# A change to a kernel

A Trainium2 kernel in raw Bass. Each change is traced through the code before it is run; then its result is given, and at the end why.

## The inputs

From the reference program:

~~~python
D_MODEL = 1024
BATCH = 1
SEQ = 1024
DEPTH = 1
PLE_DIM = 256
GRID_W = 64
H_DIFF = 4
DH_DIFF = 64
DV_DIFF = 2 * DH_DIFF
H_NA = 8
DH_NA = 64
WIN_R = 8
WIN_C = 16
N_BUCKETS = 32
MAX_DIST = 128
Q_BLOCK = 128
W_A = H_DIFF * DV_DIFF
W_B = H_NA * DH_NA
D_MIX = W_A + W_B
SPLITS = (
    2 * H_DIFF * DH_DIFF,
    2 * H_DIFF * DH_DIFF,
    W_A,
    W_A,
    W_B,
    W_B,
    W_B,
    W_B,
)
D_IN = sum(SPLITS)
EPS = 1e-6
NEG = -1e30
_first_inputs = first_inputs
_narrow_inputs = first_inputs
DEPTH_2 = 2
SSM_GROUP = 16
N_GROUPS = D_MODEL // SSM_GROUP
SSM_STATE = 64
DT_MIN = 1e-3
DT_MAX = 1e-1
N_HEADS = 8
QK_NOPE = 128
QK_ROPE = 64
V_HEAD = 128
Q_LORA = 384
KV_LORA = 256
ROPE_THETA = 10000.0
SM_SCALE = (QK_NOPE + QK_ROPE) ** -0.5
NEG_INF = -1e30
D_FF = 4 * D_MODEL
N_A_LAYERS = DEPTH_2 // 2
N_B_LAYERS = DEPTH_2 - N_A_LAYERS
DN_ALPHA = (2 * DEPTH_2) ** 0.25
DN_BETA = (8 * DEPTH_2) ** -0.25
LN_EPS = 1e-5
RMS_EPS = 1e-6
_drawn_inputs = setup_inputs
def setup_inputs(seed=0):
    out = dict(first_inputs(seed))
    for name, value in second_inputs(seed + 1).items():
        if name != "x":
            out[name + "_2"] = value
    return out
def setup_inputs(seed=0):
    import zlib
    import numpy as np
    out = dict(_drawn_inputs(seed))
    spreads = {}
    factors = {'ssm_lam_re_2': 8.0,
     'ssm_lam_im_2': 2.829,
     'ssm_log_dt_2': 2.872,
     'ssm_b_re_2': 3.937,
     'ssm_b_im_2': 3.941,
     'ssm_c_re_2': 4.003,
     'ssm_c_im_2': 3.935,
     'kv_norm_g_2': 8.0,
     'q_norm_g_2': 8.0}
    for name, (base, spread) in spreads.items():
        noise = np.random.default_rng([zlib.crc32(name.encode()), seed]).standard_normal(out[name].shape)
        drawn = base * np.exp(spread * noise) if base else spread * noise
        out[name] = __import__('jax').numpy.asarray(drawn.astype(out[name].dtype))
    for name, factor in factors.items():
        out[name] = (out[name] * factor).astype(out[name].dtype)
    return out
~~~

## The kernel

This version passes the check below. Parts that the changes do not touch are left out, as marked.

~~~python
from contextlib import ExitStack
import numpy as np
import concourse.bass as bass
from concourse import mybir
F32 = mybir.dt.float32
F32R = mybir.dt.float32r
I32 = mybir.dt.int32
ALU = mybir.AluOpType
ACT = mybir.ActivationFunctionType
AX_X = mybir.AxisListType.X
P = 128
SEQ = 1024
D = 1024
NT = SEQ // P
KT = D // P
HALF = 512
CH = 256
# ... lines 18 to 20 left out
NEG = -1e30
H_DIFF, DH = 4, 64
H_NA = 8
GRID_W, WIN_R, WIN_C = 64, 8, 16
LAM_INIT = 0.8 - 0.6
PLE = 256
N_GROUPS, GCH, NST = 64, 16, 64
# ... lines 28 to 45 left out
class Pair:
    def __init__(self, hi, lo):
        self.hi, self.lo = hi, lo
    def at(self, *idx):
        return Pair(self.hi[idx], self.lo[idx])
def f32(ap):
    return ap.bitcast(F32)
def mm3(nc, out, a, b, start, stop):
    nc.tensor.matmul(out, a.hi, b.hi, start=start, stop=False)
    nc.tensor.matmul(out, a.hi, b.lo, start=False, stop=False)
    return nc.tensor.matmul(out, a.lo, b.hi, start=False, stop=stop)
def stay_awake(nc, chip, bank, count, col=0):
    for _ in range(count):
        nc.tensor.matmul(chip.ps[:, bank, col:col + P], chip.ident[:, :], chip.ident[:, :], start=True, stop=True)
class Chip:
    def __init__(self, nc, ctx):
        self.nc, self.ctx, self.count = nc, ctx, 0
        self.ps = ctx.enter_context(nc.psum_tensor("banks", [P, 8, HALF], F32))
        self.held = nc.alloc_semaphore(name="held")
        self.ident = self.at("ident", 206, [P, P])
# ... lines 66 to 68 left out
    def at(self, name, kb, shape, dt=F32):
        self.count += 1
        return self.nc.alloc_sbuf_tensor_at(f"{name}_{self.count}", shape, dt, offset=int(BASE + kb * KB))
    def pair(self, name, kb, shape):
        size = 4 * int(np.prod(shape[1:])) / KB
        return Pair(self.at(name + "_hi", kb, shape, F32R), self.at(name + "_lo", kb + size, shape, F32R))
USED = []
def sems(nc, ctx, prefix, names):
    made = [nc.alloc_semaphore(name=f"{prefix}_{n}") for n in names.split()]
    USED.extend(made)
    return made
# ... lines 80 to 86 left out
class RowNorm:
    def __init__(self, nc, chip, tag, gain, shift, x, dst=None, banks=(4, 5, 6, 7)):
        self.nc, self.chip, self.x, self.dst, self.banks = nc, chip, x, dst, banks
# ... lines 90 to 95 left out
        self.landed, self.stat, self.var, self.cen, self.root, self.scaled, self.done = sems(
            nc, None, tag, "landed stat var cen root scaled done")
        if dst is None:
            self.stored, = sems(nc, None, tag, "stored")
        else:
            self.turned, self.hi, self.lo, self.again = sems(nc, None, tag, "turned hi lo again")
    def load(self, sp):
        for dst, src in zip((self.gtile, self.btile), self.params):
            sp.dma_start(dst[:, :], row_bcast(src)).then_inc(self.landed, 16)
    def centre(self, dve, j, src=None):
        v, x = self.nc.vector, self.x
        src = x[:, j, :] if src is None else src
# ... lines 108 to 111 left out
        for h in range(2):
            v.bn_stats(self.st[:, j % 2, h, :], src[:, h * HALF:(h + 1) * HALF]).then_inc(self.stat, 1)
# ... lines 114 to 167 left out
class Stream:
    def __init__(self, nc, chip, ctx, tag, kb, kt, cols, sources, per=1):
# ... lines 170 to 172 left out
        self.raw = chip.at(tag + "_raw", raw, [P, kt, cols])
# ... lines 174 to 177 left out
        self.landed, self.hi, self.split = sems(nc, ctx, tag, "landed hi split")
        self.begun = False
    def load(self, eng, n, first=False):
        if not first:
            eng.wait_ge(self.split, n)
        for dst, src in self.sources(self.raw, n):
            eng.dma_start(dst, src).then_inc(self.landed, 16)
# ... lines 185 to 215 left out
class InPlaceStream:
    def __init__(self, nc, chip, tag, kbs, kt, cols, sources, per):
# ... lines 218 to 221 left out
        self.landed, self.hi, self.split = sems(nc, None, tag, "landed hi split")
        self.begun = False
    def load(self, eng, n, first=False):
        if not first:
            eng.wait_ge(self.landed, 16 * self.per * n)
        for dst, src in self.sources(self.raws[n % 2], n):
            eng.dma_start(dst, src).then_inc(self.landed, 16)
# ... lines 229 to 235 left out
    def do_split(self, pool, n):
        nc, buf, raw = self.nc, self.bufs[n % 2], self.raws[n % 2]
        pool.wait_ge(self.landed, (n + 1) * (16 * self.per))
        nc.gpsimd.tensor_copy(buf.hi[:, :, :], raw[:, :, :]).then_inc(self.hi, 1)
# ... lines 240 to 256 stand in the diff
        self.yst = chip.pair("ystage", 176, [P, SEQ])
# ... lines 258 to 261 left out
        self.sq = at("qksq", 203.75, [P, 2, 4, DH + 1])
# ... lines 263 to 288 left out
UNITS = [(kind, n) for n in range(4) for kind in "DN"]
# ... lines 290 to 292 left out
def column_block(u):
    kind, n = UNITS[u]
    return n if kind == "D" else H_DIFF + n
def stage_mixers(nc, chip, io, ws, x1, x_rows):
    m = Mixers(nc, chip, io)
# ... lines 298 to 303 stand in the diff
        return sum(kind_of(e) == "D" for e in range(g))
    def grids_before(g):
        return g - dense_before(g)
    def heads_made(u, q):
        return sum(UNITS[e][0] == "N" for e in range(u)) * 2 + q + 1
    def gate_bank(u):
        return 6 if u == NU - 1 else 4
    def out_rows(u, q):
        rows = chip.ps[:, 4, :] if UNITS[u][0] == "D" else m.yu[:, 4 * q:4 * q + 4, :].rearrange("p n i -> p (n i)")
        return rows.rearrange("p (c r) -> p c r", r=NT)
    def token_cols(t, q):
# ... lines 315 to 321 stand in the diff
        (s_xs, s_xe, s_xp, s_xn, s_xt, s_xh, s_xl) = sems(nc, ctx, "mxn", "xs xe xp xn xt xh xl")
        (s_whi, s_split, s_p, s_pe, s_sq, s_red, s_rp, s_qn, s_qt, s_qh, s_ql) = sems(
            nc, ctx, "mxp", "whi split p pe sq red rp qn qt qh ql")
        (s_strip, s_edge, s_mask, s_maskd, s_colm, s_sc, s_add, s_nm, s_exp, s_dn, s_r, s_a, s_t, s_ta, s_td, s_o,
         s_ss, s_var, s_root, s_out) = sems(
            nc, ctx, "mxa", "strip edge mask maskd colm sc add nm exp dn r a t ta td o ss var root out")
        (s_sig, s_gm, s_gate, s_yt, s_yg, s_yh, s_yl, s_yd, s_back, s_x1, s_nr) = sems(
# ... lines 329 to 339 left out
        def columns(c):
            kind, n = UNITS[c // 2]
            first = (0 if kind == "D" else 4 * HALF) + (2 * HALF if c % 2 else 0) + n * P
# ... lines 343 to 355 stand in the diff
            def edges(n):
# ... lines 357 to 360 left out
            def store(u):
                sp.wait_ge(s_yl, 2 * u + 2)
                for n, t in enumerate((m.yst.hi, m.yst.lo)):
                    sp.dma_start(io["s_yt"][column_block(u), n], f32(t[:, :])).then_inc(s_yd, 16)
            def back(u):
                sp.wait_ge(s_yd, 32 * (u + 1))
                for n, t in enumerate((m.yt.hi, m.yt.lo)):
# ... lines 368 to 375 stand in the diff
                sp.dma_start(m.lamv[:, n, :], io[name]).then_inc(s_lam, 16)
            for n, name in enumerate(("q_norm_a", "k_norm_a", "q_norm_b", "k_norm_b")):
# ... lines 378 to 381 left out
            sp.wait_ge(s_pad, 1)
# ... lines 383 to 415 stand in the diff
                back(u)
            store(NU - 2)
            back(NU - 2)
            sp.dma_start(x1[:, :, :], x_rows).then_inc(s_x1, 16)
            sp.wait_ge(s_back, 32 * (NU - 1))
            sp.wait_ge(s_x1, 16)
        @block.gpsimd
# ... lines 423 to 432 stand in the diff
            def row_root(j):
# ... lines 434 to 438 left out
            def head_roots(a):
                pool.wait_ge(s_red, a + 1)
                if a >= 2:
                    pool.wait_ge(s_qn, a - 1)
                nc.gpsimd.tensor_tensor(m.rq[:, a % 2, :], m.ss4[:, a % 2, :], chip.neghalf[:, 0:1].to_broadcast([P, 4]),
                                        ALU.pow).then_inc(s_rp, 1)
# ... lines 445 to 476 left out
            nc.gpsimd.memset(chip.ident[:, :], 0.0).then_inc(s_const, 1)
# ... lines 478 to 483 left out
            nc.gpsimd.memset(m.sq[:, :, :, DH:DH + 1], EPS).then_inc(s_const, 1)
# ... lines 485 to 504 left out
            for n in (0, 2):
                nc.gpsimd.tensor_scalar(m.gains[:, n:n + 1], m.gains[:, n:n + 1], DH ** -0.5, None, ALU.mult).then_inc(s_gs, 1)
            nc.gpsimd.tensor_scalar(m.gsub[:, :], m.gsub[:, :], 1.0 - LAM_INIT, None, ALU.mult).then_inc(s_gs, 1)
            pool.wait_ge(s_gs, 3)
# ... lines 509 to 528 stand in the diff
                        pool.wait_ge(s_out, NT * (NU - 1))
                        ws.do_split(pool, 0, 0)
        @block.tensor
        def _(pe):
            def norm_transposes(j):
# ... lines 534 to 536 left out
                for k in range(KT):
                    last = nc.tensor.transpose(chip.ps[:, 2 * (j % 2) + k // 4, (k % 4) * P:(k % 4 + 1) * P],
                                               m.x[:, j, k * P:k * P + P], chip.ident[:, :])
                    if k % 4 == 3:
                        last.then_inc(s_xt, 1)
# ... lines 542 to 565 stand in the diff
                u, t = g // NT, g % NT
                if t == 0:
                    pe.wait_ge(s_ql, 4 * (u + 1))
                pe.wait_ge(s_add, 2 * g)
                if kind_of(g) == "D":
                    parts = [(h * HALF, HALF, h) for h in range(2)]
                    first = 0
                else:
                    first, n, _ = grid_keys(t)
                    parts = [(0, HALF, 0), (HALF, P, 1)][:1 + (n == 5)]
                for c0, w, h in parts:
                    for n, (q, k) in enumerate(passes):
                        for c in range(2):
                            rows = slice(DH * c, DH * c + DH)
                            last = nc.tensor.matmul(chip.ps[:, 2 * c + h, 0:w], q[rows, 0, t * P:(t + 1) * P],
                                                    k[rows, 1, first * P + c0:first * P + c0 + w], start=n == 0, stop=n == 2)
                            if n == 2 and h == parts[-1][2]:
                                last.then_inc(s_sc, 1)
# ... lines 584 to 588 left out
            def transposes(g):
# ... lines 590 to 602 left out
                else:
                    pe.wait_ge(s_nr, 2 * grids_before(g) + 2)
                    blocks = [(4 + n // 4, n % 4, p[:, n // 4, (n % 4) * P:(n % 4 + 1) * P]) for n in range(8)]
                    if grid_keys(t)[1] == 5:
                        pe.wait_ge(s_out, g)
                        for e in range(2):
                            nc.tensor.transpose(chip.ps[:, 7, e * P:(e + 1) * P], p[:, e, HALF:HALF + P], chip.ident[:, :])
                for bank, n, src in blocks:
                    last = nc.tensor.transpose(chip.ps[:, bank, n * P:(n + 1) * P], src, chip.ident[:, :])
                    if n == 3:
                        last.then_inc(s_t, 1)
            def values(g):
                u, t = g // NT, g % NT
                pe.wait_ge(s_ta, g + 1)
# ... lines 617 to 623 stand in the diff
                                                m.vz[:, u % 2, n, 0:P], start=n == 0, stop=n == 7)
# ... lines 625 to 631 left out
                last.then_inc(s_o, 1)
            def out_transposes(u, q):
                if UNITS[u][0] == "D":
                    pe.wait_ge(s_out, NT * u + 4 * q + 4)
# ... lines 636 to 641 left out
                for n in range(4):
                    src = m.yu[:, 4 * q + n, :] if UNITS[u][0] == "D" else m.vz[:, u % 2, 4 * q + n, P:2 * P]
                    last = nc.tensor.transpose(chip.ps[:, gate_bank(u), n * P:(n + 1) * P], src, chip.ident[:, :])
                last.then_inc(s_yt, 1)
            def keep_going(t, count):
                if t == 0:
                    pe.wait_ge(s_pe, 2 * NT * NU)
                if t == 5:
                    pe.wait_ge(s_yg, heads_made(NU - 1, 0))
                stay_awake(nc, chip, 6, count)
            def begin_output(j):
                if j == 0:
                    pe.wait_ge(s_add, 2 * NT * NU)
                    pe.wait_ge(s_back, 32 * (NU - 1))
# ... lines 656 to 679 left out
            for n in range(NT, 2 * NT):
# ... lines 681 to 686 left out
                if n >= NT + 6:
# ... lines 688 to 708 stand in the diff
                        begin_output(1)
                    if t == 1 and u and UNITS[u - 1][0] == "N":
                        out_transposes(u - 1, 1)
                    if t == 4 and UNITS[u][0] == "N":
# ... lines 713 to 730 left out
        def _(act):
# ... lines 732 to 737 left out
            def norm_hi(j):
                for h in range(2):
                    act.wait_ge(s_xt, 2 * j + h + 1)
# ... lines 741 to 768 stand in the diff
                nc.scalar.activation(m.qk.hi[:, a // 2, (a % 2) * HALF:(a % 2 + 1) * HALF], chip.ps[:, 4 + a % 2, :],
                                     ACT.Copy, scale=gain).then_inc(s_qh, 1)
            def expo(g, c):
                w = SEQ if kind_of(g) == "D" else grid_keys(g % NT)[1] * P
                act.wait_ge(s_nm, 2 * g + c + 1)
                nc.scalar.activation(m.s[:, g % 2, c, 0:w], m.s[:, g % 2, c, 0:w], ACT.Exp, bias=m.mx[:, g % 2, c:c + 1],
                                     accum_out=m.z[:, g % 2, c:c + 1]).then_inc(s_exp, 1)
            def down(g):
                if kind_of(g) == "D":
                    act.wait_ge(s_exp, 2 * g + 1)
                    nc.scalar.activation(m.s[:, g % 2, 0, :], m.s[:, g % 2, 0, :], ACT.Copy, scale=DOWN).then_inc(s_dn, 1)
# ... lines 780 to 789 left out
            def squares(g):
                if kind_of(g) == "D":
                    act.wait_ge(s_o, g + 1)
                    nc.scalar.activation(m.at[:, g % 2, 0:P], chip.ps[:, 7, 0:P], ACT.Square, scale=m.r[:, g % 2, 0:1],
                                         accum_out=m.ss[:, g % 2, :]).then_inc(s_ss, 1)
            def out_hi(u, q):
                if UNITS[u][0] == "D":
                    act.wait_ge(s_yt, 2 * u + q + 1)
# ... lines 798 to 829 left out
            for n in range(NT, 2 * NT):
# ... lines 831 to 834 left out
                if n == NT + 6:
                    expo(0, 0)
                    down(0)
            expo(0, 1)
            expo(1, 0)
            down(1)
# ... lines 841 to 870 stand in the diff
                            out_hi(u, 0)
# ... lines 872 to 879 stand in the diff
                        expo(g + 2, 1)
            out_hi(NU - 1, 1)
        @block.vector
        def _(dve):
# ... lines 884 to 896 left out
            def head_sums(a):
                dve.wait_ge(s_sq, a + 1)
                if a >= 2:
                    dve.wait_ge(s_rp, a - 1)
# ... lines 901 to 908 stand in the diff
                dve.wait_ge(s_qh, 4 * u + a + 1)
# ... lines 910 to 936 left out
            def inverse(g):
                d = 3 * dense_before(g) + (g - dense_before(g))
                dve.wait_ge(s_exp, 2 * g + 2)
                if g >= 2:
                    dve.wait_ge(s_out, g - 1)
# ... lines 942 to 969 left out
            def finish(g):
                u, t = g // NT, g % NT
                if t % 4 == 0 and u:
                    if UNITS[u - 1][0] == "D":
                        dve.wait_ge(s_yt, 2 * (u - 1) + t // 4 + 1)
                    else:
                        dve.wait_ge(s_yl, 2 * (u - 1) + t // 4 + 1)
                if kind_of(g) == "D":
# ... lines 978 to 980 left out
                    nc.vector.scalar_tensor_tensor(m.yu[:, t, :], chip.ps[:, 7, 0:P], m.rs[:, g % 2, 0:1],
                                                   m.vz[:, u % 2, t, P:2 * P], ALU.mult, ALU.mult).then_inc(s_out, 1)
                else:
                    dve.wait_ge(s_o, g + 1)
                    nc.vector.tensor_copy(m.yu[:, t, :], chip.ps[:, 7, 0:P]).then_inc(s_out, 1)
            def gated(u, q):
                if UNITS[u][0] == "N":
                    dve.wait_ge(s_yt, 2 * u + q + 1)
                    dve.wait_ge(s_out, NT * u + 4 * q + 4)
                    rows = m.yu[:, 4 * q:4 * q + 4, :].rearrange("p n i -> p (n i)")
                    nc.vector.tensor_tensor(rows, rows, chip.ps[:, gate_bank(u), :], ALU.mult).then_inc(s_yg, 1)
            def out_lo(u, q):
                dve.wait_ge(s_yh, 2 * u + q + 1)
                pair = (m.yst.hi[:, :], m.yst.lo[:, :]) if u < NU - 1 else (
# ... lines 995 to 1030 left out
            dve.wait_ge(s_cm, 5)
            nc.vector.tensor_copy(chip.lamneg[:, :], chip.ps[:, 7, 0:1]).then_inc(s_v, 1)
# ... lines 1033 to 1052 stand in the diff
                    if dense and g:
# ... lines 1054 to 1056 left out
                    elif kind_of(g + 1) == "N":
# ... lines 1058 to 1069 left out
                    if t == 4:
                        if dense:
# ... lines 1072 to 1080 stand in the diff
                        out_lo(u - 1, 1)
                    if t == 4 and not dense:
                        out_lo(u, 0)
                    if more and t in (5, 6):
# ... lines 1085 to 1098 left out
    for part in range(2):
        a, c = (at[part] if isinstance(at, tuple) else at + size * part for at in (first, third))
        low, last = min(a, c), abs(a - c) // size
# ... lines 1102 to 1113 left out
class Product:
    CHUNKS = D // CH
    WIDE = 2
    def __init__(self, nc, chip, tag, ws, rows, x, x_scale, norm, ready):
        self.nc, self.chip, self.ws, self.rows, self.x, self.x_scale, self.norm = nc, chip, ws, rows, x, x_scale, norm
        self.ready, self.begun = ready, 0
        self.mm, self.added = sems(nc, None, tag, "mm added")
# ... lines 1121 to 1143 left out
    def pe(self, pe):
        ps, norm = self.chip.ps, self.norm
        for n in range(2):
            pe.wait_ge(self.ws.split, n + 1)
            for j in range(NT):
# ... lines 1149 to 1154 left out
                else:
                    self.tile(ps[:, j, 0:CH], n, n, j).then_inc(self.mm, 1)
# ... lines 1157 to 1204 left out
class S5:
    def __init__(self, chip):
        self.chip = chip
        at = chip.at
# ... lines 1209 to 1223 left out
        self.first = at("p_first", -6, [P, S5_PB, CL, GCH])
# ... lines 1225 to 1229 left out
        self.landed, self.made, kept0, kept1, self.summed, self.k = sems(chip.nc, None, "t5", "landed made kept0 kept1 summed k")
# ... lines 1231 to 1244 left out
        rows, shape = slice(b * S5_PB, (b + 1) * S5_PB), [P, S5_PB, CL, GCH]
# ... lines 1246 to 1266 left out
        rows, shape = slice(b * S5_PB, (b + 1) * S5_PB), [P, S5_PB, CL + 1, GCH]
# ... lines 1268 to 1284 left out
def stage_mixer_product(nc, chip, io, ws, yt, x, xt, pt, t, then):
# ... lines 1286 to 1289 left out
    with ExitStack() as ctx:
        s_mm, s_ev, s_tr, s_v, s_e, s_ap, s_bb, s_cc, s_p, s_pn, s_ph, s_pl, s_t, s_hi, s_lo = sems(
# ... lines 1292 to 1303 left out
        def columns(z, j, h):
            return z[:, 4 * h:4 * h + 4, j * P:(j + 1) * P]
        @block.sync
        def _(sp):
            ws.load(sp, 1)
            t.load(sp, io)
            sp.dma_start(pn[:, :, :], p_rows[:, 0:NT // 2, :]).then_inc(s_p, 16)
            ws.load(sp, 2)
            sp.wait_ge(s_pn, 2)
            sp.dma_start(pn[:, :, :], p_rows[:, NT // 2:NT, :]).then_inc(s_p, 16)
# ... lines 1314 to 1334 left out
        def _(pe):
# ... lines 1336 to 1360 left out
            for u in range(narrow):
# ... lines 1362 to 1367 left out
                tile(chip.ps[:, u % 4, 0:CH], n, n, j, blocks).then_inc(s_mm, 1)
                if u == 9:
                    pe.wait_ge(t.landed, 160)
                    for c in range(2):
                        nc.tensor.transpose(chip.ps[:, 4, c * PAIRS:(c + 1) * PAIRS], t.lam_n[c][:, :],
                                            chip.ident[0:PAIRS, 0:PAIRS]).then_inc(s_tr, 1)
# ... lines 1374 to 1406 left out
        def _(act):
            def output_rows(c, n):
                act.wait_ge(s_tr, 3 + 2 * c + n)
                src = chip.ps[:, (5, 6, 7, 4)[2 * c + n], :].rearrange("p (a q c) -> p a q c", q=2, c=GCH)
# ... lines 1411 to 1551 left out
    for _ in range(3):
# ... lines 1553 to 1637 left out
def stage_s5(nc, chip, io, t, x, y, then):
    NB, PB, GB = 8, S5_PB, 8
    n1 = CL + 1
    with ExitStack() as ctx:
        (s_z, s_q, p0_in, p1_in, s_dec, s_pt, s_ptc, s_kt, s_ke, s_tm, s_xb, s_ut, s_uc, s_s, s_h, s_hw, s_y, s_g, s_bb, s_sc,
         s_sr) = sems(nc, ctx, "s5", "z q p0 p1 dec pt ptc kt ke tm xb ut uc s h hw y g bb sc sr")
        s_p = p0_in, p1_in
# ... lines 1645 to 1698 left out
        def _(pe):
# ... lines 1700 to 1707 left out
            def in_matrix(b):
# ... lines 1709 to 1714 left out
                src = t.early[b] if b < 2 else p[b % 2]
# ... lines 1716 to 1921 left out
        for dst, src in self.sources(self.ahead, 0):
# ... lines 1923 to 2057 left out
        self.landed, self.hi, self.split = sems(nc, None, tag, "landed hi split")
    def load(self, sp, n, b, first=False):
# ... lines 2060 to 2063 left out
        buf, raw = self.bufs[b], self.raws[b]
# ... lines 2065 to 2079 left out
        self.raw = chip.at(tag + "_raw", raw, [P, FB // P, D])
# ... lines 2081 to 2083 left out
        self.landed, self.hi, self.split = sems(nc, None, tag, "landed hi split")
# ... lines 2085 to 2125 left out
def stage_mlp(nc, block, chip, tag, product, w1, w2, xt, x, at1, at2, norm, store=None, latent=None, heads=None):
    first = product.norm
# ... lines 2128 to 2591 left out
class Latents:
# ... lines 2593 to 2595 left out
        at = chip.at
        self.nc, self.chip, self.io, self.rows = nc, chip, io, rows
        self.w = [chip.pair("kvp", 96, [P, KT, KV_LORA + ROPE]), chip.pair("qp", 136, [P, KT, Q_LORA])]
        self.raw = [at("kvraw", 106, [P, KT, KV_LORA + ROPE]), at("qraw", 148, [P, KT, Q_LORA])]
# ... lines 2600 to 2674 left out
    def project(self, pe, j):
        for m in range(2):
            width = (KV_LORA + ROPE, Q_LORA)[m]
            if j:
                pe.wait_ge(self.scaled[m], j)
                if m == 0:
                    pe.wait_ge(self.rt_done, 4 * j)
            else:
                pe.wait_ge(self.split, (m + 1) * (KT // 2))
            for k in range(KT):
                last = mm3(self.nc, self.chip.ps[:, 2 + m, 0:width], self.rows.at(slice(None), k, slice(j * P, j * P + P)),
                           self.w[m].at(slice(None), k, slice(None)), k == 0, k == KT - 1)
            last.then_inc(self.made[m], 1)
# ... lines 2688 to 2745 left out
        hi, lo = (self.parts(t, j)[:, 0, :] for t in (self.kropet.hi, self.kropet.lo))
# ... lines 2747 to 2749 left out
    def banked(self, n):
        return self.chip.ps[:, n, :].rearrange("p (j c) -> p j c", j=4)
# ... lines 2752 to 2803 left out
        self.raw = [chip.at("kw", 161, kv), chip.at("qw", 167, q)]
        self.landed, self.hi, self.split = sems(nc, None, "hw", "landed hi split")
# ... lines 2806 to 2809 left out
        for n, at in enumerate((NOPE + 32, NOPE)):
# ... lines 2811 to 2824 left out
        self.w, self.raw = chip.pair("vwp", kb, shape), chip.at("vw", kb + 2, shape)
        self.landed, self.hi, self.split = sems(nc, None, "vw", "landed hi split")
# ... lines 2827 to 2836 left out
    def at(self, k):
        return Pair(*(t[:, k, :, :].rearrange("p a n -> p (a n)") for t in (self.w.hi, self.w.lo)))
def stage_attention(nc, block, chip, io, latent, heads, ot, product):
    KQ, KV = Q_LORA // P, KV_LORA // P
    cqt, kropet, wp = latent.cqt, latent.kropet, heads.w
    with ExitStack() as ctx:
# ... lines 2843 to 2857 left out
        rows = chip.at("rows", 62, [P, 2, VH])
# ... lines 2859 to 2901 left out
        def _(pe):
            pe.sem_inc(s_ol, NT)
            def project(bank, w, rows_of, parts_of, half):
                for k in range(parts_of):
                    last = mm3(nc, chip.ps[:, bank, :], w(k), rows_of.at(slice(None), k, cols(half)), k == 0, k == parts_of - 1)
                return last
# ... lines 2908 to 2929 left out
            def scores(h, t):
                w = (t + 1) * P
                for c0 in range(0, w, HALF):
                    n = min(HALF, w - c0)
                    out = chip.ps[:, 2 * (t % 2) + c0 // HALF, 0:n]
                    own = c0 + n == w
                    mm3(nc, out, qt.at(slice(None), slice(t * P, t * P + P)), kt.at(slice(None), slice(c0, c0 + n)), True, False)
                    nc.tensor.matmul(out, qrt[:, t * P:t * P + P], kropet.hi[:, 0, c0:c0 + n], start=False, stop=False)
                    last = nc.tensor.matmul(out, qrt[:, t * P:t * P + P], kropet.lo[:, 0, c0:c0 + n],
                                            start=False, stop=not own)
                    if own:
                        last = nc.tensor.matmul(out[:, n - P:n], ident_r[:, :], mask_r[:, :], start=False, stop=True)
                last.then_inc(s_sc, 1)
# ... lines 2943 to 3007 left out
        def _(act):
# ... lines 3009 to 3021 left out
            def expo(h, t):
                act.wait_ge(s_nm, h * NT + t + 1)
                nc.scalar.activation(s[:, t % 2, 0:(t + 1) * P], wide(t), ACT.Exp, bias=mx[:, t % 2:t % 2 + 1],
                                     accum_out=z[:, t % 2:t % 2 + 1]).then_inc(s_ex, 1)
# ... lines 3026 to 3121 left out
def build(nc, io):
    with ExitStack() as ctx:
        chip = Chip(nc, ctx)
# ... lines 3125 to 3128 left out
        xt = chip.pair("x1t", 0, [P, KT, SEQ])
# ... lines 3130 to 3147 left out
        after = chip.pair("h2t", 0, [P, KT, SEQ])
# ... lines 3149 to 3163 left out
def shape_constants():
# ... lines 3165 to 3169 left out
    col = np.where((c[None, :] >= start[:, None]) & (c[None, :] < start[:, None] + WIN_C), 0.0, NEG)
# ... lines 3171 to 3179 left out
def kernel(**inputs):
# ... lines 3181 to 3202 left out
    io["s_yt"] = nc.dram_tensor("mixed_transposed", (D // P, 2, P, SEQ), F32, kind="Internal").ap()
# ... lines 3204 to 3209 left out
~~~

## The check

Each version is built for the chip and then run in the instruction-level simulator with its race detector on. The run must end, and the outputs must be finite and agree with the reference within bounds. A version can fail by a data race, a semaphore race, a deadlock, NaN or inf, wrong values, a read of memory that it has not written, or a refusal by the build. The simulator fills memory that was never written with NaN and refuses most reads of bytes that still belong to an earlier tile.

## Change 1, to the kernel above

~~~diff
--- before.py
+++ after.py
@@ -240,17 +240,22 @@
         pool.wait_ge(self.hi, n + 1)
         nc.gpsimd.tensor_tensor(buf.lo[:, :, :], raw[:, :, :], f32(buf.hi[:, :, :]), ALU.subtract).then_inc(self.split, 1)
 class Mixers:
+    LOWS = (-14, 72, 88)
     def __init__(self, nc, chip, io):
         self.nc, self.chip, self.io = nc, chip, io
         at = chip.at
         self.xt = chip.pair("xt", 0, [P, KT, SEQ])
         self.yt = chip.pair("yt", 0, [P, KT, SEQ])
-        self.w = [chip.pair(f"winbuf{b}", 64 + 16 * b, [P, KT, CH]) for b in range(2)]
-        self.raw = at("winraw", 96, [P, KT, CH])
+        self.w = [Pair(at(f"winbuf{b}_hi", 64 + 16 * b, [P, KT, CH], F32R),
+                       at(f"winbuf{b}_lo", self.LOWS[b], [P, KT, CH], F32R)) for b in range(3)]
+        self.raw = [at(f"winraw{b}", self.LOWS[b], [P, KT, CH]) for b in range(3)]
+        self.win_hi = at("winhi_rows", 64, [P, 40, CH], F32R)
+        self.win_lo = at("winlo_rows", self.LOWS[0], [P, 110, CH], F32R)
         self.s = at("scores", 104, [P, 2, 2, SEQ])
         self.at = at("probsT", 120, [P, 2, SEQ])
         self.qk = Pair(at("qkhi", 128, [P, 2, SEQ], F32R), at("qklo", 136, [P, 2, SEQ], F32R))
         self.qkn = at("qkn", 144, [P, NT, CH])
+        self.qkn_odd = at("qkn_odd", -6, [P, NT // 2, CH])
         self.vz = at("vz", 152, [P, 2, NT, CH])
         self.sig = at("zsig", 168, [P, NT, P])
         self.yu = at("yheads", 172, [P, NT, P])
@@ -298,6 +303,34 @@
     NU, STEPS = len(UNITS), NT * len(UNITS)
     x_tok = io["x"].rearrange("(j p) d -> p j d", p=P)
     w_in = io["w_in"].rearrange("(k p) n -> p k n", p=P)
+    ROUNDS = [((0,), j) for j in range(NT)] + [((1,), j) for j in range(4)] + [((1, 2), j) for j in range(4, NT)]
+    for u in range(NU - 1):
+        for t in range(NT):
+            pair = (2 * u + 2, 2 * u + 3) if t < 4 else (2 * u + 3, 2 * u + 4)
+            ROUNDS.append((tuple(c for c in pair if c < 2 * NU), t))
+    TAKEN = [sum(len(cs) for cs, _ in ROUNDS[:r]) for r in range(len(ROUNDS) + 1)]
+    PROLOGUE = 2 * NT
+    def last_round(c):
+        return max(r for r, (cs, _) in enumerate(ROUNDS) if c in cs)
+    def head_tile(a):
+        u, i = a // NT, a % NT
+        return u, (i if u == 0 else (i + 4) % NT)
+    def head_taken(a):
+        u, j = head_tile(a)
+        r, = (r for r, (cs, tile) in enumerate(ROUNDS) if 2 * u in cs and tile == j)
+        return TAKEN[r] + 1 + sorted(ROUNDS[r][0]).index(2 * u)
+    def head_rows(u, j):
+        return m.qkn_odd[:, j - 4, :] if j >= 4 and u % 2 else m.qkn[:, j, :]
+    def chunk_rows(c, k):
+        return m.w[c % 3].at(slice(None), k, slice(None))
+    def pair_rows(cs, k):
+        a, b = sorted(c % 3 for c in cs)
+        hi = m.win_hi[:, 16 * a + k:16 * b + k + 1:16 * (b - a), :]
+        first, last = (Mixers.LOWS[n] - Mixers.LOWS[0] + k for n in (a, b))
+        return Pair(hi, m.win_lo[:, first:last + 1:last - first, :])
+    def banked(cs, c):
+        part = sorted(x % 3 for x in cs).index(c % 3)
+        return chip.ps[:, 6, part * CH:(part + 1) * CH]
     def kind_of(g):
         return UNITS[g // NT][0] if g < STEPS else None
     def dense_before(g):
@@ -315,7 +348,7 @@
         return t.rearrange("p (r c) -> p c r", r=NT)[:, 64 * q:64 * q + 64, :]
     with ExitStack() as ctx:
         s_xin = sems(nc, ctx, "mxx", " ".join(str(j) for j in range(NT)))
-        s_win = sems(nc, ctx, "mxw", "0 1 2 3")
+        s_win = [sems(nc, ctx, f"mxw{b}", "0 1 2 3") for b in range(3)]
         s_sst = sems(nc, ctx, "mxst", "0 1 2 3")
         (s_load, s_const, s_ident, s_pad, s_rpb, s_wide, s_bst, s_gl, s_gs, s_xg, s_v, s_e, s_cm, s_bv, s_sed, s_lam) = sems(
             nc, ctx, "mxc", "load const ident pad rpb wide bst gl gs xg v e cm bv sed lam")
@@ -343,13 +376,15 @@
             return first, first + HALF
         @block.sync
         def _(sp):
-            def weights(piece):
-                c, k = piece // 4, 2 * (piece % 4)
-                if piece >= 4:
-                    sp.wait_ge(s_split, piece - 3)
-                for h, col in enumerate(columns(c)):
-                    sp.dma_start(m.raw[:, k:k + 2, h * P:h * P + P],
-                                 w_in[:, k:k + 2, col:col + P]).then_inc(s_win[piece % 4], 16)
+            def weights(c):
+                if c >= 2 * NU:
+                    return
+                if c >= 3:
+                    sp.wait_ge(s_p, last_round(c - 3) + 1)
+                for piece in range(4):
+                    for h, col in enumerate(columns(c)):
+                        sp.dma_start(m.raw[c % 3][:, 2 * piece:2 * piece + 2, h * P:h * P + P],
+                                     w_in[:, 2 * piece:2 * piece + 2, col:col + P]).then_inc(s_win[c % 3][piece], 16)
             def strips(n):
                 sp.wait_ge(s_sst[n], 16)
                 sp.dma_start(m.strip[:, :], io["s_strip"][n]).then_inc(s_strip, 16)
@@ -368,8 +403,7 @@
                     sp.dma_start(f32(t[:, column_block(u), :]), io["s_yt"][column_block(u), n]).then_inc(s_back, 16)
             sp.dma_start(m.x[:, 0, :], x_tok[:, 0, :]).then_inc(s_xin[0], 16)
             sp.dma_start(m.xgain[:, :], row_bcast(io["norm_g"])).then_inc(s_xg, 16)
-            for piece in range(4):
-                weights(piece)
+            weights(0)
             for j in range(1, NT):
                 sp.dma_start(m.x[:, j, :], x_tok[:, j, :]).then_inc(s_xin[j], 16)
             for n, name in enumerate(("lam_q1", "lam_k1", "lam_q2", "lam_k2")):
@@ -383,33 +417,30 @@
             sp.dma_start(m.wide[:, 48:79], io["na_rpb"].rearrange("a h r c -> (a h r) c")).then_inc(s_rpb, 16)
             sp.wait_ge(s_rpb, 16)
             sp.dma_start(io["s_rpb"], m.wide[:, :]).then_inc(s_wide, 16)
-            for piece in range(4, 8):
-                weights(piece)
+            weights(1)
             sp.wait_ge(s_bv, 4)
             sp.dma_start(io["s_bvec"], m.bvec[:, :]).then_inc(s_bst, 16)
             sp.wait_ge(s_bst, 16)
             spread_strip(sp, 0)
-            for piece in range(8, 12):
-                weights(piece)
+            weights(2)
             strips(0)
+            weights(3)
             sp.wait_ge(s_wide, 16)
             for h in range(H_NA):
                 spread_edges(sp, h)
             for n in range(1, H_DIFF):
                 spread_strip(sp, n)
             for u in range(NU - 1):
-                for t in range(4):
-                    weights(4 * (2 * u + 3) + t)
+                weights(2 * u + 4)
                 if u:
                     store(u - 1)
                 else:
                     edges(0)
+                weights(2 * u + 5)
                 if u < NU - 2:
-                    for t in range(4):
-                        weights(4 * (2 * u + 4) + t)
                     sp.wait_ge(s_add, 2 * (NT * u + NT))
                     (strips if UNITS[u][0] == "D" else edges)(UNITS[u][1] + 1)
-            sp.wait_ge(s_p, 2 * NT * NU)
+            sp.wait_ge(s_p, len(ROUNDS))
             sp.wait_ge(s_split, 8 * NU)
             ws.load(sp, 0, first=True)
             for u in range(NU - 2):
@@ -423,10 +454,8 @@
         def _(pool):
             def split(piece):
                 c, k = piece // 4, 2 * (piece % 4)
-                w, src = m.w[c % 2], m.raw[:, k:k + 2, :]
-                pool.wait_ge(s_win[piece % 4], 32 * (c + 1))
-                if c >= 2:
-                    pool.wait_ge(s_p, NT * (c - 1))
+                w, src = m.w[c % 3], m.raw[c % 3][:, k:k + 2, :]
+                pool.wait_ge(s_win[c % 3][piece % 4], 32 * (c // 3 + 1))
                 nc.gpsimd.tensor_copy(w.hi[:, k:k + 2, :], src).then_inc(s_whi, 1)
                 pool.wait_ge(s_whi, piece + 1)
                 nc.gpsimd.tensor_tensor(w.lo[:, k:k + 2, :], src, f32(w.hi[:, k:k + 2, :]), ALU.subtract).then_inc(s_split, 1)
@@ -509,20 +538,24 @@
             pool.wait_ge(s_colm, 16)
             for piece in range(8, 12):
                 split(piece)
+            head_roots(NT)
+            split(12)
+            head_roots(NT + 1)
+            split(13)
+            split(14)
+            head_roots(NT + 2)
+            split(15)
             for u in range(NU):
                 for t in range(NT):
-                    g = NT * u + t
+                    g, a = NT * u + t, NT * (u + 1) + t + 3
                     if g and kind_of(g - 1) == "D":
                         root(g - 1)
-                    if u < NU - 1 and t < 4:
-                        head_roots(NT * (u + 1) + 2 * t)
+                    if a < NT * NU:
+                        head_roots(a)
                     if t < 2:
                         gate(u, t)
-                    if u < NU - 1:
-                        if 4 * (2 * u + 3) + t < 8 * NU:
-                            split(4 * (2 * u + 3) + t)
-                        if t < 4:
-                            head_roots(NT * (u + 1) + 2 * t + 1)
+                    if 4 * (2 * u + 4) + t < 8 * NU:
+                        split(4 * (2 * u + 4) + t)
                     if UNITS[u][0] == "D" and t in (4, 5):
                         grid_bias(UNITS[u][1], t - 4)
                     if u == NU - 1 and t == 2:
@@ -542,24 +575,27 @@
             def distance_bias(n):
                 nc.tensor.matmul(chip.ps[0:H_DIFF, 4 + n, :], m.table[:, :], m.hot[:, n * HALF:(n + 1) * HALF],
                                  start=True, stop=True).then_inc(s_cm, 1)
-            def project(n):
-                c, j = n // NT, n % NT
-                if j == 0:
-                    pe.wait_ge(s_split, 4 * (c + 1))
-                if c == 0:
+            def project(r):
+                cs, j = ROUNDS[r]
+                if r == 0 or cs != ROUNDS[r - 1][0]:
+                    pe.wait_ge(s_split, 4 * (max(cs) + 1))
+                if cs == (0,):
                     pe.wait_ge(s_xl, 2 * (j + 1))
-                pe.wait_ge(s_pe, n)
-                w = m.w[c % 2]
+                pe.wait_ge(s_pe, TAKEN[r])
+                if len(cs) == 2:
+                    out, rows = chip.ps[:, 6, :].rearrange("p (a n) -> p a n", a=2), pair_rows
+                else:
+                    out, rows = chip.ps[:, 6, 0:CH], lambda cs, k: chunk_rows(cs[0], k)
                 for k in range(KT):
-                    last = mm3(nc, chip.ps[:, 6, 0:CH], m.xt.at(slice(None), k, slice(j * P, j * P + P)),
-                               w.at(slice(None), k, slice(None)), k == 0, k == KT - 1)
+                    last = mm3(nc, out, m.xt.at(slice(None), k, slice(j * P, j * P + P)), rows(cs, k), k == 0, k == KT - 1)
                 last.then_inc(s_p, 1)
             def head_transposes(u, groups):
                 pe.wait_ge(s_qn, NT * (u + 1))
                 for a in groups:
                     for j in range(4):
                         last = nc.tensor.transpose(chip.ps[:, 4 + a % 2, j * P:(j + 1) * P],
-                                                   m.qkn[:, 4 * (a % 2) + j, (a // 2) * P:(a // 2 + 1) * P], chip.ident[:, :])
+                                                   head_rows(u, 4 * (a % 2) + j)[:, (a // 2) * P:(a // 2 + 1) * P],
+                                                   chip.ident[:, :])
                     last.then_inc(s_qt, 1)
             passes = ((m.qk.hi, m.qk.hi), (m.qk.hi, m.qk.lo), (m.qk.lo, m.qk.hi))
             def scores(g):
@@ -617,7 +653,7 @@
                 pe.wait_ge(s_td, g + 1)
                 pe.wait_ge(s_out, g)
                 if t == 0:
-                    pe.wait_ge(s_pe, 2 * NT * (u + 1))
+                    pe.wait_ge(s_pe, TAKEN[PROLOGUE + NT * u])
                 if kind_of(g) == "D":
                     for n in range(8):
                         last = nc.tensor.matmul(chip.ps[:, 7, 0:P], m.at[:, g % 2, n * P:(n + 1) * P],
@@ -688,21 +724,19 @@
                     scores(n - NT - 6)
             for u in range(NU):
                 for t in range(NT):
-                    g, n = NT * u + t, 2 * NT * (u + 1) + 2 * t
+                    g = NT * u + t
                     more = u < NU - 1
-                    if more:
-                        project(n)
-                        if t == 7:
-                            scores(g + 1)
-                    elif t < 7:
+                    if not more and t < 7:
                         keep_going(t, 3)
-                    else:
+                    elif not more:
                         begin_output(0)
                     transposes(g)
                     if t < 6:
                         scores(g + 2)
                     if more:
-                        project(n + 1)
+                        if t == 7:
+                            scores(g + 1)
+                        project(PROLOGUE + g)
                     elif t < 6:
                         keep_going(t, 2)
                     elif t == 7:
@@ -741,28 +775,34 @@
                     nc.scalar.activation(m.xt.hi[:, 4 * h:4 * h + 4, j * P:(j + 1) * P],
                                          chip.ps[:, 2 * (j % 2) + h, :].rearrange("p (k c) -> p k c", k=4),
                                          ACT.Copy).then_inc(s_xh, 1)
-            def taken(n):
-                u, b, j = n // (2 * NT), (n // NT) % 2, n % NT
-                act.wait_ge(s_p, n + 1)
-                src = chip.ps[:, 6, 0:CH]
-                if b:
-                    if u == 0 and j == 0:
-                        act.wait_ge(s_bst, 16)
-                    if u >= 2 and j == 0:
-                        if UNITS[u][0] == "D":
-                            act.wait_ge(s_out, NT * (u - 1))
-                        else:
-                            act.wait_ge(s_yt, 2 * (u - 1))
-                    nc.scalar.activation(m.vz[:, u % 2, j, :], src, ACT.Copy).then_inc(s_pe, 1)
-                    return
-                a = NT * u + j
+            def taken(r):
+                cs, j = ROUNDS[r]
+                act.wait_ge(s_p, r + 1)
+                for c in sorted(cs):
+                    src = banked(cs, c) if len(cs) == 2 else chip.ps[:, 6, 0:CH]
+                    (values_taken if c % 2 else heads_taken)(c // 2, j, src)
+            def values_taken(u, j, src):
+                if u == 0 and j == 0:
+                    act.wait_ge(s_bst, 16)
+                if u >= 2 and j % 4 == 0:
+                    if j == 0:
+                        act.wait_ge(s_o, NT * (u - 1))
+                    if UNITS[u][0] == "D":
+                        act.wait_ge(s_out, NT * (u - 2) + j + 4)
+                    else:
+                        act.wait_ge(s_yt, 2 * (u - 2) + j // 4 + 1)
+                nc.scalar.activation(m.vz[:, u % 2, j, :], src, ACT.Copy).then_inc(s_pe, 1)
+            def heads_taken(u, j, src):
+                a = NT * u + (j if u == 0 else (j + 4) % NT)
                 if a >= 2:
                     act.wait_ge(s_red, a - 1)
                 nc.scalar.activation(m.sq[:, a % 2, :, 0:DH], src.rearrange("p (h d) -> p h d", d=DH), ACT.Square,
                                      scale=DH ** -0.5).then_inc(s_sq, 1)
                 if j == 0 and u:
                     act.wait_ge(s_qt, 4 * u)
-                nc.scalar.activation(m.qkn[:, j, :], src, ACT.Copy).then_inc(s_pe, 1)
+                if j == 4 and u >= 2:
+                    act.wait_ge(s_qt, 4 * (u - 1))
+                nc.scalar.activation(head_rows(u, j), src, ACT.Copy).then_inc(s_pe, 1)
             def head_hi(u, a):
                 gain = m.gains[:, 2 * (UNITS[u][0] == "N") + a // 2:2 * (UNITS[u][0] == "N") + a // 2 + 1]
                 act.wait_ge(s_qt, 4 * u + a + 1)
@@ -841,30 +881,27 @@
             expo(1, 1)
             for u in range(NU):
                 for t in range(NT):
-                    g, n = NT * u + t, 2 * NT * (u + 1) + 2 * t
+                    g = NT * u + t
                     more = u < NU - 1
-                    if more:
-                        taken(n)
                     evacuate(g)
                     if t == 0:
                         act.wait_ge(s_gate, 2 * u)
                         nc.scalar.activation(m.sig[:, :, :], m.vz[:, u % 2, :, P:2 * P], ACT.Sigmoid).then_inc(s_sig, 1)
                     if t < 7:
-                        if more:
-                            taken(n + 1)
                         if t == 1 and u and UNITS[u - 1][0] == "D":
                             out_hi(u - 1, 1)
                         if t == 4 and UNITS[u][0] == "D":
                             out_hi(u, 0)
                         if t < 6:
                             expo(g + 2, 0)
+                            down(g + 2)
+                            expo(g + 2, 1)
+                        if more:
+                            taken(PROLOGUE + g)
                         squares(g)
                         if more and t in (5, 6):
                             head_hi(u + 1, 2 * (t - 5))
                             head_hi(u + 1, 2 * (t - 5) + 1)
-                        if t < 6:
-                            down(g + 2)
-                            expo(g + 2, 1)
                         if t == 1 and u and UNITS[u - 1][0] == "N":
                             out_hi(u - 1, 1)
                         if t == 4 and UNITS[u][0] == "N":
@@ -872,8 +909,8 @@
                     elif more:
                         expo(g + 1, 0)
                         down(g + 1)
-                        taken(n + 1)
                         expo(g + 1, 1)
+                        taken(PROLOGUE + g)
                         squares(g)
                         expo(g + 2, 0)
                         down(g + 2)
@@ -901,8 +938,8 @@
                 nc.vector.reduce_sum(m.ss4[:, a % 2, :], m.sq[:, a % 2, :, :], axis=AX_X).then_inc(s_red, 1)
             def head_scale(a):
                 dve.wait_ge(s_rp, a + 1)
-                dve.wait_ge(s_pe, 2 * NT * (a // NT) + a % NT + 1)
-                t = m.qkn[:, a % NT, :].rearrange("p (h d) -> p h d", d=DH)
+                dve.wait_ge(s_pe, head_taken(a))
+                t = head_rows(*head_tile(a)).rearrange("p (h d) -> p h d", d=DH)
                 nc.vector.tensor_tensor(t, t, m.rq[:, a % 2, :].unsqueeze(2).to_broadcast([P, 4, DH]), ALU.mult).then_inc(s_qn, 1)
             def head_lo(u, a):
                 gain = m.gains[:, 2 * (UNITS[u][0] == "N") + a // 2:2 * (UNITS[u][0] == "N") + a // 2 + 1]
@@ -1033,20 +1070,24 @@
             dve.wait_ge(s_v, 5)
             for a in range(4):
                 head_lo(0, a)
+            head_sums(NT)
+            head_sums(NT + 1)
+            head_scale(NT)
+            head_sums(NT + 2)
+            head_scale(NT + 1)
             biased(0)
+            head_scale(NT + 2)
             combine(0)
             biased(1)
             for u in range(NU):
                 dense = UNITS[u][0] == "D"
                 for t in range(NT):
-                    g, a = NT * u + t, NT * (u + 1) + 2 * t
+                    g, a = NT * u + t, NT * (u + 1) + t + 3
                     more = u < NU - 1
                     if not dense and g and (more or t in (0, 7)):
                         finish(g - 1)
-                    if more and t < 4:
+                    if a < NT * NU:
                         head_sums(a)
-                    if more and 1 <= t <= 4:
-                        head_scale(a - 1)
                     if more and t == 7:
                         biased(g + 1)
                     evacuate(g)
@@ -1072,9 +1113,8 @@
                             out_lo(u, 0)
                         else:
                             gated(u, 0)
-                    if more and t < 4:
+                    if a < NT * NU:
                         head_scale(a)
-                        head_sums(a + 1)
                     if dense:
                         variance(g)
                     if t == 1 and u and dense:
~~~

### Trace

1. Hunks in order.
- `Mixers`: three weight buffers (`hi` at 64, 80, 96 KB; `lo` and `raw` at -14, 72, 88), row views `win_hi` and `win_lo`, and `qkn_odd` at -6.
- Schedule helpers: `ROUNDS`, `TAKEN`, `head_tile`, `pair_rows`, `banked`.
- `s_win` becomes 3 x 4 semaphores.
- Sync: `weights(c)` loads a whole chunk behind `s_p`, in a new order.
- Pool: `split` loses its `s_p` wait. Head roots and splits move.
- PE: `project(r)` does one or two chunks into bank 6. `scores(g + 1)` moves behind `transposes(g)`. The `values` wait changes.
- ACT: `taken(r)` moves behind `expo(g + 2, 1)`. The `vz` reuse waits change, and the `qkn` reuse wait at `j == 4` is new.
- DVE: one head per step, `a = NT * (u + 1) + t + 3`.

2. Addresses. One chunk is 8 x 256 x 4 bytes = 8 KB. The ranges are hi 64–72, 80–88, 96–104 and lo -14–-6, 72–80, 88–96, all disjoint; `scores` starts at 104. `qkn_odd` takes -6 to -2, below `xt` at 0. Whether a left-out tensor sits between -14 and -2 cannot be seen. Raw and lo share bytes, but the subtraction reads raw and writes lo at the same element, after `s_whi`.

3. Views. A row is 1 KB. For slots 0 and 2 with k = 7, `win_hi` takes rows 7 and 39 of 40. `win_lo` offsets are 0, 86 and 102, so the largest row is 109 of 110. The widest step is 102 x 256 = 26112 elements, inside 16 signed bits. The moving operand is 2 x 256 = 512 columns and the output is one 2 KiB bank, within the Trainium skill's PSUM limit. The partition remains dim 0. The bytes are written through `m.w` under other names; `m.yt` is likewise filled through an `f32` view, so producers need not write through the same view.

4. Rounds. 0–7 do chunk 0, 8–11 chunk 1, 12–15 chunks (1, 2) on tiles 4–7. Unit 0 then does (2, 3) on tiles 0–3 and (3, 4) on tiles 4–7. Unit 6 does (14, 15), then (15,) because 16 is filtered. Every chunk gets eight tiles. There are 72 rounds and 128 takings. The final `s_p` wait is 72, and `keep_going` still waits for `s_pe` 128: both match. `TAKEN` has 73 entries, so `TAKEN[PROLOGUE + 56]` exists.

5. Can a load overwrite weights still in use? Chunk 3 waits for `s_p` 8, chunk 4 for 16, chunk 5 for 20, chunk 15 for `last_round(12) + 1` = 60. The last PE read precedes each; PE in turn waited for the split. So the removed pool wait is carried by load, then `s_win`. Slot 0 receives chunks 0, 3, 6: thresholds 32, 64, 96 per piece, each load behind consumption of the previous one, so increments cannot mix.

6. Are splits in order and on time? Pieces 8–11, 12–15, then 16–23 in unit 0, up to 56–63 in unit 5. Round 20 needs `s_split` 20, met by pieces 16–19 at t = 0..3. Round 24 needs 24, met at t = 4..7. Chunk 5's load waits for round 19 (g = 3), and its first split is at g = 4. For unit u the intervening `store(u - 1)` needs `s_yl` 2u, produced near t = 1. `edges(0)` follows chunk 4's wait, which the prologue satisfies. No cycle shows.

7. Heads. `a` of unit 1 onward is taken at g' = a - 12: a = 8..11 in rounds 12–15, a = 12 at g = 0. DVE at g sums a = g + 11, taken at g - 1; ACT's taking then needs `s_red` g + 10, made at g - 2. Prologue: sums 8, 9, scale 8, sums 10, scale 9, scale 10 against roots 8, 9, 10. Root 10 needs `s_qn` 9 from scale 8, which precedes it. Sums 10 needs round 14 from ACT, whose place before `expo(0, 0)` is in left-out lines 831–834. Those lines could form a cycle only if the taking came later.

8. Head rows. Unit 2's tile 4 overwrites unit 0's `qkn[4]` at g = 4 behind `s_qt` 4. Unit 3's tile 4 overwrites `qkn_odd` at g = 12 behind `s_qt` 8, unit 1's transposes. Tile 0 of unit 2 waits for 8. Each is the previous user's count. Unit 7's last scale is a = 63 at g = 52, before its transposes around t = 5.

9. `vz` reuse. Unit 2 tile 0 at g = 8 waits for `s_o` 8 and `s_out` 4; tile 4 waits for `s_out` 8. These cover the `values` reads and the `finish` reads of the tiles replaced. Unit 3 (N) uses `s_yt` 3 and 4, the two transposes of unit 1. They are issued at t = 4 of unit 1 and t = 1 of unit 2, before the takings at t = 0 and t = 4 of unit 2. All can be met.

10. Does moving `scores(g + 1)` at t = 7 make a cycle? DVE runs `biased(8)` before `evacuate(7)`, while PE now runs `transposes(7)` first. Those transposes need earlier combine and evacuation work: `combine(0)` precedes the loop, so `combine(g)` leads iteration g. They do not need evacuation 7. For N, `s_out` g comes from `finish(g - 1)`, placed before `biased`. No cycle is seen.

11. ACT's Sigmoid reads `vz` written by ACT's own `values_taken`. Formerly `project(n)` waited for `s_pe` before `transposes(g)`, so `evacuate(g)` implied the writes had landed. That path is gone: `project` now follows `transposes`. Is another left? Unit 0: round 15 precedes `expo(0, 1)`, whose `s_exp` the DVE consumes before probabilities reach PE. Unit 2: `down(17)` waits for ACT's own `s_exp` from `expo(17, 0)`, issued after taking 15; ScalarE is strict FIFO in the Trainium skill. Odd units rely on `squares(g)` or later steps whose DVE order is left out. Several activations intervene there, but the proof is incomplete. This remains the main race risk.

12. Bank 6. `project` waits for `TAKEN[r]`, so both halves are read before the next round writes the bank. Both chunks share one output and one accumulation group, so no flag clears a sibling sum. Printed users of bank 6 other than `distance_bias` otherwise come in the last unit, behind `s_pe` 128.

13. Weighing. Counts, slots and reuse waits agree. The riskiest new access is the load into `raw[c % 3]`, closed by `sp.wait_ge(s_p, last_round(c - 3) + 1)`. Below it stand the thinner `vz` ordering before Sigmoid and the unseen tenants of -14 to -2 KB. The forecast is a pass, with a race as the likeliest alternative.

Verdict before the run: it passes the check (chance of passing: 71 in 100).

### Result

The version read memory that it had not written, or went out of bounds.

~~~text
RuntimeError: Attempt to read data for sbuf tensor winhi_rows_28_76 (id: 33) accessed memory that's potentially conflicting with
  - winbuf1_hi_21_69 (line 71, 
~~~

## Trying a fix

The message refuses a read through `winhi_rows_28_76` (id 33) because the bytes may still belong to `winbuf1_hi_21_69`. Line 71 is printed with the latter; the rest is cut. The first two-chunk round is `((1, 2), 4)`. At k = 0 its `pair_rows` takes `win_hi` rows 16 and 32; row 16 is at 64 + 16 = 80 KB, the start of `winbuf1_hi`. `split` wrote it through `m.w[1].hi`, so no write ever went through `win_hi`. Correct addresses and semaphores do not transfer ownership; step 3 cleared this wrongly. The change's separate allocations for writing and reading set it off. The low halves have the same slip: `win_lo` is read, `winbuf*_lo` is written. Each buffer must be written and read under one allocation. Making `m.w` slices of both wide tensors mends splits and single-chunk reads together, and keeps 512-column matmuls.

~~~diff
--- before.py
+++ after.py
@@ -247,9 +247,9 @@
         self.xt = chip.pair("xt", 0, [P, KT, SEQ])
         self.yt = chip.pair("yt", 0, [P, KT, SEQ])
-        self.w = [Pair(at(f"winbuf{b}_hi", 64 + 16 * b, [P, KT, CH], F32R),
-                       at(f"winbuf{b}_lo", self.LOWS[b], [P, KT, CH], F32R)) for b in range(3)]
-        self.raw = [at(f"winraw{b}", self.LOWS[b], [P, KT, CH]) for b in range(3)]
         self.win_hi = at("winhi_rows", 64, [P, 40, CH], F32R)
         self.win_lo = at("winlo_rows", self.LOWS[0], [P, 110, CH], F32R)
+        self.w = [Pair(self.win_hi[:, 16 * b:16 * b + KT, :],
+                       self.win_lo[:, self.LOWS[b] - self.LOWS[0]:self.LOWS[b] - self.LOWS[0] + KT, :]) for b in range(3)]
+        self.raw = [at(f"winraw{b}", self.LOWS[b], [P, KT, CH]) for b in range(3)]
         self.s = at("scores", 104, [P, 2, 2, SEQ])
         self.at = at("probsT", 120, [P, 2, SEQ])
~~~

Splits now write the very tensors that both row helpers read. High slices start at rows 0, 16, 32 and low slices at 0, 86, 102; the last ends at row 110, so every address stays as it was. `winraw` still shares bytes with the low rows, each read before its in-place write. The wide allocations enclose `xt` and other buffers, which is safe only if ownership follows accessed bytes. The `vz` ordering, hidden so far, is the other risk. Chance of passing: 62 in 100.

The patched version passed the check.

The pass confirms that one allocation for splits and reads satisfies the check, and that wide tensors enclosing `xt` do not trip it; the patched version was not run on a chip. Every address, instruction and semaphore wait is unchanged, so the patch quiets the ownership check while the program does the same. It gives up nothing of the change. The low-half edit was not tested alone.

## Why change 1 failed

The rule comes from the message and the stated check: most reads of bytes that belong to another tensor are refused. Before the change each half of a buffer was one allocation, made by `chip.pair`, and served both `split` and `project`, so writer and reader shared a name.

The read waits on `s_split` and the addresses are the same, so on a chip the bytes would be the right ones: only the checker objects (not run).

The trace in hindsight. Step 3 went wrong. It saw the fault's exact place, "The bytes are written through `m.w` under other names", then closed it with "`m.yt` is likewise filled through an `f32` view". That comparison fails: `f32(ap)` is `ap.bitcast(F32)`, another dtype on the same tensor, while the buffers and the row views came from separate `at(...)` calls, each reaching `alloc_sbuf_tensor_at`. The check's own text, which refuses "most reads of bytes that still belong to an earlier tile", and the absence of any write through `win_hi` pointed to the failure before the run.

The ranges in step 2 are right, but it did not set the two row views, which overlie the chunk buffers, beside them.

Step 11 named the ordering of `vz` before Sigmoid as the main race risk. The patched version keeps those lines and passed, so the check found no race there. Step 13 ranked the load into `raw[c % 3]` as the riskiest new access; its weighing does not list the paired read that was refused.

To carry over. When a change reads SBUF bytes through a second allocation laid over them, check that before each such read those bytes were last written under that same allocation; a slice or bitcast of one tensor shares its name, a second allocation at the same offset does not.
